# A change to a kernel

A Trainium2 kernel in Tile for eight cores. Each change is traced through the code before it is run; then its result is given, and at the end why.

## The inputs

From the reference program:

~~~python
D_MODEL = 1024
BATCH = 1
SEQ = 512
DEPTH = 1
HEAD_DIM = 64
NSA_HEADS = 8
NSA_KV_HEADS = 2
SWA_HEADS = 8
SWA_KV_HEADS = 2
N_HEADS = NSA_HEADS + SWA_HEADS
MIX_WIDTH = N_HEADS * HEAD_DIM
CMP_LEN = 32
CMP_STRIDE = 16
CMP_HIDDEN = 128
SEL_LEN = 64
N_SEL = 16
NSA_WINDOW = 512
NSA_Q_BLOCK = 64
SWA_WINDOW = 128
SWA_Q_BLOCK = 128
D_FF = 2816
CONV_W = 3
PLE_DIM = 256
RMS_EPS = 1e-6
NEG_INF = -1e30
FORCE_BONUS = 1e6
NSA_Q_W = NSA_HEADS * HEAD_DIM
NSA_KV_W = NSA_KV_HEADS * HEAD_DIM
NSA_GATE_W = 3 * NSA_HEADS
SWA_Q_W = SWA_HEADS * HEAD_DIM
SWA_KV_W = SWA_KV_HEADS * HEAD_DIM
IN_SPLITS = [NSA_Q_W] + [NSA_KV_W] * 6 + [NSA_GATE_W, SWA_Q_W, SWA_KV_W, SWA_KV_W]
IN_WIDTH = sum(IN_SPLITS)
IN_SPLIT_POINTS = [int(v) for v in np.cumsum(IN_SPLITS)[:-1]]
kernel_name = 'hybrid_nsa_swa_sink_convffn_block'
_drawn_inputs = setup_float32
def setup_float32(seed: int = 0) -> dict:
    key = jax.random.key(0)
    ks = jax.random.split(key, 24)
    f32 = jnp.float32
    L = DEPTH
    def nrm(k, shape, scale):
        return jax.random.normal(k, shape, f32) * scale
    def gain(k):
        return 1.0 + 0.02 * jax.random.normal(k, (L, D_MODEL), f32)
    return {
        'x': nrm(ks[0], (BATCH, SEQ, D_MODEL), 1.0),
        'p': nrm(ks[1], (DEPTH, BATCH, SEQ, PLE_DIM), 1.0),
        'attn_pre_g': gain(ks[2]),
        'w_in': nrm(ks[3], (L, D_MODEL, IN_WIDTH), D_MODEL ** -0.5),
        'cmp_pe_k': nrm(ks[4], (L, CMP_LEN, HEAD_DIM), 0.02),
        'cmp_w1_k': nrm(ks[5], (L, CMP_LEN * HEAD_DIM, CMP_HIDDEN), (CMP_LEN * HEAD_DIM) ** -0.5),
        'cmp_w2_k': nrm(ks[6], (L, CMP_HIDDEN, HEAD_DIM), CMP_HIDDEN ** -0.5),
        'cmp_pe_v': nrm(ks[7], (L, CMP_LEN, HEAD_DIM), 0.02),
        'cmp_w1_v': nrm(ks[8], (L, CMP_LEN * HEAD_DIM, CMP_HIDDEN), (CMP_LEN * HEAD_DIM) ** -0.5),
        'cmp_w2_v': nrm(ks[9], (L, CMP_HIDDEN, HEAD_DIM), CMP_HIDDEN ** -0.5),
        'sinks': nrm(ks[10], (L, SWA_HEADS), 1.0),
        'w_o': nrm(ks[11], (L, MIX_WIDTH, D_MODEL), MIX_WIDTH ** -0.5),
        'attn_post_g': gain(ks[12]),
        'mlp_pre_g': gain(ks[13]),
        'w_gate_up': nrm(ks[14], (L, D_MODEL, 2 * D_FF), D_MODEL ** -0.5),
        'conv_w': nrm(ks[15], (L, CONV_W, D_FF), CONV_W ** -0.5),
        'conv_b': nrm(ks[16], (L, D_FF), 0.01),
        'w_down': nrm(ks[17], (L, D_FF, D_MODEL), D_FF ** -0.5),
        'mlp_post_g': gain(ks[18]),
        'w_ple': nrm(ks[19], (L, PLE_DIM, D_MODEL), PLE_DIM ** -0.5),
        'w_ple_gate': nrm(ks[20], (L, D_MODEL, D_MODEL), D_MODEL ** -0.5),
    }
def setup_float32(seed=0):
    import zlib
    import numpy as np
    out = dict(_drawn_inputs(seed))
    spreads = {}
    factors = {'cmp_pe_k': 8.0,
     'cmp_pe_v': 6.058,
     'attn_post_g': 3.629,
     'mlp_pre_g': 3.42,
     'conv_b': 23.411,
     'mlp_post_g': 18.652}
    for name, (base, spread) in spreads.items():
        noise = np.random.default_rng([zlib.crc32(name.encode()), seed]).standard_normal(out[name].shape)
        drawn = base * np.exp(spread * noise) if base else spread * noise
        out[name] = __import__('jax').numpy.asarray(drawn.astype(out[name].dtype))
    for name, factor in factors.items():
        out[name] = (out[name] * factor).astype(out[name].dtype)
    return out
def setup_inputs():
    return {k: jnp.asarray(v).astype(jnp.bfloat16) for k, v in setup_float32(0).items()}
~~~

## The kernel

This version passes the check below.

~~~python
import numpy as np
import concourse.bass as bass
from concourse import mybir
from concourse.libnrt import PhysicalAddress, get_dma_mask_from_physical, logical_to_physical_core_id
from concourse.kernels.custom_comms.subchip_allgather import plan
from concourse.kernels.custom_comms.operand import DstId, remote_transfer
BF = mybir.dt.bfloat16
F32 = mybir.dt.float32
ACT = mybir.ActivationFunctionType
ALU = mybir.AluOpType
AX = mybir.AxisListType
G8 = [list(range(8))]
EPS = 1e-6
NEG = -1e30
def input_shard_spec():
    return {}
def _slopes():
    s = np.exp2(-8.0 * (np.arange(16, dtype=np.float64) + 1.0) / 16)
    return np.stack([s[8:], s[:8]], axis=1).astype(np.float32)
def kernel(tc, ins, outs):
    nc = tc.nc
    out = outs[0]
    R = nc.partition_id()
    g64 = (R // 4) * 64
    q4 = R % 4
    q2 = (R // 2) % 2
    slopes_d = nc.inline_tensor(_slopes(), name="slopes")
    x = ins["x"][0]
    w_in = ins["w_in"][0].rearrange("(c p) f -> p c f", p=128)
    with tc.sbuf_pool(name="const", bufs=1) as cp, \
         tc.sbuf_pool(name="work", bufs=2) as wp, \
         tc.psum_pool(name="ps", bufs=1) as pp:
        def sb(shape, dt, name, tag=None):
            return cp.tile(shape, dt, name=name, tag=tag or name)
        def mmps(name="mm"):
            return pp.tile([128, 512], F32, tag="mm", name=name, bufs=4)
        def tpps(name="tp"):
            return pp.tile([128, 1024], BF, tag="mm", name=name, bufs=4)
        def ops(name="o"):
            return pp.tile([128, 512], F32, tag="o", name=name, bufs=4)
        E = mybir.EngineType
        order = tc.manual_schedule(engines={E.PE, E.Activation, E.DVE, E.SP, E.Pool})
        order.__enter__()
        def gate(dma, ins):
            tc.add_manual_dep(dma.ins, ins.ins.name,
                              mybir.DependencyInfo(mybir.DependencyClass.Sync, mybir.DependencyReason.DATA), reason="load gate")
        epst = sb([128, 1], F32, "epst")
        nc.vector.memset(epst[:], EPS)
        dmy = sb([128, 1], F32, "dmy")
        def preload(func):
            nc.scalar.activation(dmy[:], epst[:], func)
        idb = sb([128, 128], BF, "idb")
        nc.gpsimd.memset(idb[:], 0.0)
        nc.gpsimd.affine_select(idb[:], idb[:], pattern=[[-1, 128]], base=0, channel_multiplier=1,
                                compare_op=ALU.not_equal, fill=1.0)
        idf = sb([128, 128], F32, "idf")
        nc.vector.tensor_copy(idf[:], idb[:])
        onesb = sb([128, 128], BF, "onesb")
        nc.vector.memset(onesb[:], 1.0)
        sel = sb([128, 16], BF, "sel")
        nc.gpsimd.tensor_copy(sel[:], idb[:, bass.ds(R * 16, 16)])
        stage = sb([24, 128], BF, "stage")
        preload(ACT.Sqrt)
        xn = sb([128, 4, 1024], BF, "xn", "xnhall")
        nc.sync.dma_start(out=xn[:, 0, :], in_=x[0:128, :])
        stg0 = sb([8, 128], BF, "stg0")
        nc.scalar.dma_start(out=stg0[:], in_=ins["attn_pre_g"][0].rearrange("(c p) -> c p", p=128))
        for i, nm in enumerate(["attn_post_g", "mlp_pre_g", "mlp_post_g"]):
            nc.gpsimd.dma_start(out=stage[i * 8:(i + 1) * 8, :], in_=ins[nm][0].rearrange("(c p) -> c p", p=128))
        for i in range(1, 4):
            nc.sync.dma_start(out=xn[:, i, :], in_=x[i * 128:(i + 1) * 128, :])
        wkv = sb([128, 8, 128], BF, "wkv")
        nc.sync.dma_start(out=wkv[:, :, 0:64], in_=w_in[:, :, bass.ds(1024 + 128 * q4 - 512 * q2 + g64, 64)])
        nc.sync.dma_start(out=wkv[:, :, 64:128], in_=w_in[:, :, bass.ds(512 + 128 * q4 + 1048 * q2 + g64, 64)])
        wq = sb([128, 8, 128], BF, "wq")
        nc.sync.dma_start(out=wq[:, :, 0:64], in_=w_in[:, :, bass.ds(R * 64, 64)])
        nc.sync.dma_start(out=wq[:, :, 64:128], in_=w_in[:, :, bass.ds(1304 + R * 64, 64)])
        wgt = sb([128, 8, 3], BF, "wgt")
        nc.sync.dma_start(out=wgt[:], in_=w_in[:, :, bass.ds(1280 + R * 3, 3)])
        w1 = sb([128, 2, 32, 128], BF, "w1", "w1fall")
        w1d = [ins[nm][0].rearrange("(l d) h -> d l h", d=64) for nm in ("cmp_w1_k", "cmp_w1_v")]
        nc.sync.dma_start(out=w1[64:128, 0], in_=w1d[0])
        w2 = sb([128, 2, 64], BF, "w2")
        nc.sync.dma_start(out=w2[:, 0, :], in_=ins["cmp_w2_k"][0])
        nc.sync.dma_start(out=w2[:, 1, :], in_=ins["cmp_w2_v"][0])
        cvs = sb([4, 352], BF, "cvs")
        nc.sync.dma_start(out=cvs[0:3, :], in_=ins["conv_w"][0, :, bass.ds(R * 352, 352)])
        nc.sync.dma_start(out=cvs[3:4, :], in_=ins["conv_b"][0:1, bass.ds(R * 352, 352)])
        pes = sb([32, 128], BF, "pes")
        nc.gpsimd.dma_start(out=pes[:, 0:64], in_=ins["cmp_pe_k"][0])
        nc.gpsimd.dma_start(out=pes[:, 64:128], in_=ins["cmp_pe_v"][0])
        slp = sb([128, 2], F32, "slp")
        nc.gpsimd.dma_start(out=slp[:], in_=slopes_d[bass.ds(R, 1), :].to_broadcast([128, 2]))
        cst = sb([128, 1], BF, "cst")
        nc.gpsimd.dma_start(out=cst[:], in_=ins["sinks"][0:1, bass.ds(R, 1)].to_broadcast([128, 1]))
        pn = sb([128, 4, 256], BF, "pn")
        wo = sb([128, 8, 1024], BF, "wo")
        wg = sb([128, 8, 704], BF, "wg")
        wgd = ins["w_gate_up"][0].rearrange("(c p) f -> p c f", p=128)
        wd = sb([128, 3, 1024], BF, "wd")
        wpl = sb([128, 2, 1024], BF, "wpl")
        kio = sb([128, 512], F32, "kio", "kmg")
        nc.gpsimd.iota(kio[:], pattern=[[1, 512]], base=-384, channel_multiplier=0, allow_small_or_imprecise_dtypes=True)
        pio = sb([128, 4], F32, "pio")
        nc.gpsimd.iota(pio[:], pattern=[[-128, 4]], base=0, channel_multiplier=1, allow_small_or_imprecise_dtypes=True)
        cio = sb([128, 4, 31], F32, "cio")
        nc.gpsimd.iota(cio[:], pattern=[[0, 4], [16, 31]], base=31, channel_multiplier=0, allow_small_or_imprecise_dtypes=True)
        mD = sb([128, 128], BF, "mD")
        nc.gpsimd.memset(mD[:], 0.0)
        nc.gpsimd.affine_select(mD[:], mD[:], pattern=[[1, 128]], base=0, channel_multiplier=-1, compare_op=ALU.is_ge, fill=NEG)
        mS = sb([128, 128], BF, "mS")
        nc.gpsimd.memset(mS[:], 0.0)
        nc.gpsimd.affine_select(mS[:], mS[:], pattern=[[-1, 128]], base=-1, channel_multiplier=1, compare_op=ALU.is_ge, fill=NEG)
        vld = sb([128, 4], F32, "vld")
        nc.gpsimd.memset(vld[:], 1.0)
        nc.gpsimd.affine_select(vld[:], vld[:], pattern=[[128, 4]], base=-31, channel_multiplier=1, compare_op=ALU.is_ge, fill=0.0)
        def warm(n):
            f = ops("warm")
            for _ in range(n):
                nc.tensor.matmul(f[:], lhsT=idb[:], rhs=idb[:].unsqueeze(1).to_broadcast([128, 4, 128]), start=True, stop=True)
        def fill(n, f):
            for _ in range(n):
                nc.tensor.matmul(f[:], lhsT=idb[:], rhs=idb[:].unsqueeze(1).to_broadcast([128, 4, 128]), start=True, stop=True)
        xt = sb([128, 8, 512], BF, "xt")
        ss = sb([128, 4], F32, "ss")
        ms = sb([128, 4], F32, "ms")
        rr = sb([128, 4], F32, "rr")
        gn = sb([128, 32], F32, "gn")
        junk = wp.tile([128, 1024], BF, name="junk", bufs=1)
        warm(4)
        gpb = tpps("gpb")
        nc.tensor.transpose(gpb[:, 0:8], stg0[:], idb[0:8, 0:8])
        nc.vector.tensor_copy(gn[:, 0:8], gpb[:, 0:8])
        for i in range(4):
            tp = tpps()
            tq = tpps("tq") if i == 3 else tp
            for c in range(8):
                nc.tensor.transpose((tq if c > 5 else tp)[:, c * 128:(c + 1) * 128], xn[:, i, c * 128:(c + 1) * 128], idb[:])
            nc.scalar.activation(junk[:], xn[:, i, :], ACT.Square, accum_out=ss[:, i:i + 1])
            src = tp[:].rearrange("p (c t) -> p c t", c=8)
            if i == 3:
                nc.scalar.activation(ms[:], ss[:], ACT.Sqrt, scale=1.0 / 1024, bias=epst[:])
                nc.vector.reciprocal(rr[:], ms[:])
            nd = 6 if i == 3 else 8
            nc.vector.tensor_tensor(xt[:, 0:nd, i * 128:(i + 1) * 128], src[:, 0:nd], gn[:, 0:nd].unsqueeze(2).to_broadcast([128, nd, 128]), op=ALU.mult)
            for c in range(nd, 8):
                nc.scalar.activation(xt[:, c, i * 128:(i + 1) * 128], tq[:, c * 128:(c + 1) * 128], ACT.Copy, scale=gn[:, c:c + 1])
        def proj(w):
            ps = mmps("prj")
            for c in range(8):
                nc.tensor.matmul(ps[:], lhsT=w[:, c, :], rhs=xt[:, c, :], start=(c == 0), stop=(c == 7))
            return ps
        kvg = sb([128, 4, 544], BF, "kvg")
        og = sb([64, 8, 128], BF, "og")
        hall = [sb([128, 8, 256], BF, f"hall{h}") for h in range(2)]
        rb2 = sb([128, 8, 64], F32, "rb2")
        YP = ((0, 1), (2, 3), (4, 5), (6,), (7,))
        ytmp = [sb([128, 8, len(cc_), 64], BF, f"ytmp{p}") for p, cc_ in enumerate(YP)]
        block = tc.collective(replica_groups=G8, shared_outs=[kvg[:, :, 0:512], og[:], hall[0][:], hall[1][:], rb2[:]] + [t[:] for t in ytmp], sems=10)
        cc = block.__enter__()
        sems = cc.sems
        kvps = ops("kvps")
        rps = ops("rps")
        gtp = ops("gtp")
        def gates(tiles):
            for i in tiles:
                for c in range(8):
                    nc.tensor.matmul(gtp[:, i * 3:(i + 1) * 3], lhsT=xt[:, c, i * 128:(i + 1) * 128], rhs=wgt[:, c, :],
                                     start=(c == 0), stop=(c == 7))
        for i in range(4):
            if i == 2:
                for t in range(4):
                    nc.tensor.matmul(rps[:, t * 128:(t + 1) * 128], lhsT=rr[:, t:t + 1].to_broadcast([128, 128]), rhs=idf[:], start=True, stop=True)
            for c in range(8):
                nc.tensor.matmul(kvps[:, i * 128:(i + 1) * 128], lhsT=wkv[:, c, :], rhs=xt[:, c, i * 128:(i + 1) * 128], start=(c == 0), stop=(c == 7))
        rbc = sb([128, 512], F32, "rbc")
        nc.scalar.copy(rbc[:], rps[:])
        preload(ACT.Exp)
        kv = sb([128, 512], BF, "kv")
        nc.vector.tensor_tensor(kv[:], kvps[:], rbc[:], op=ALU.mult)
        sem = sems[0]
        for arm in tc.SwitchCoreId([mybir.EngineType.Pool], n=256):
            me = plan(4, arm.node_id_4 & 1)[arm.pa.phys]
            for w in [me.writes[me.rank ^ k] for k in (2, 3, 1, 0)]:
                pa = PhysicalAddress.from_phys(w.dst)
                cc.remote_dma_fused([remote_transfer(dst_ids=[DstId(rid=pa.rid, pnc=pa.pnc)], dma_engine_mask=0xffff,
                                                     remote_sem=sem.sem, src=kv[:], dst=kvg[:, me.rank, 0:512])])
        cc.wait_inc(sem, 64, acquire=[kvg[:, :, 0:512]])
        tN = sb([128, 512], F32, "tN", "tng")
        nc.vector.tensor_scalar(tN[:], kio[:], slp[:, 0:1], None, op0=ALU.mult)
        nc.gpsimd.affine_select(tN[:], tN[:], pattern=[[-1, 512]], base=384, channel_multiplier=1, compare_op=ALU.is_ge, fill=NEG)
        tS = sb([128, 256], F32, "tS")
        nc.vector.tensor_scalar(tS[:], kio[:, 256:512], slp[:, 1:2], None, op0=ALU.mult)
        nc.gpsimd.affine_select(tS[:], tS[:], pattern=[[-1, 256]], base=128, channel_multiplier=1, compare_op=ALU.is_ge, fill=NEG)
        nc.gpsimd.affine_select(tS[:], tS[:], pattern=[[1, 256]], base=-1, channel_multiplier=-1, compare_op=ALU.is_ge, fill=NEG)
        tC = sb([128, 4, 31], F32, "tC")
        nc.vector.tensor_scalar(tC[:], cio[:], slp[:, 0:1], None, op0=ALU.mult)
        nc.gpsimd.affine_select(tC[:], tC[:], pattern=[[128, 4], [-16, 31]], base=-31, channel_multiplier=1, compare_op=ALU.is_ge, fill=NEG)
        bN = sb([128, 4], F32, "bN")
        nc.vector.tensor_scalar(bN[:], pio[:], slp[:, 0:1], None, op0=ALU.mult)
        bS = sb([128, 2], F32, "bS")
        nc.vector.tensor_scalar(bS[:], pio[:, 0:2], slp[:, 1:2], None, op0=ALU.mult)
        skq = sb([128, 2], F32, "skq")
        nc.vector.tensor_tensor(skq[:, 0:1], bS[:, 0:1], cst[:], op=ALU.add)
        g_ = nc.vector.tensor_scalar(skq[:, 1:2], skq[:, 0:1], -1.0, None, op0=ALU.mult)
        gate(nc.sync.dma_start(out=w1[64:128, 1], in_=w1d[1]), g_)
        nc.sync.dma_start(out=wo[0:64], in_=ins["w_o"][0, 0:512].rearrange("(r d) f -> d r f", d=64))
        nc.sync.dma_start(out=wo[64:128], in_=ins["w_o"][0, 512:1024].rearrange("(r d) f -> d r f", d=64))
        nc.sync.dma_start(out=pn[:], in_=ins["p"][0, 0].rearrange("(t p) d -> p t d", t=4))
        qT = sb([128, 512], BF, "qT")
        pep = tpps("pep")
        nc.tensor.transpose(pep[64:128, 0:32], pes[:, 0:64], idb[0:32, 0:32])
        nc.tensor.transpose(pep[64:128, 32:64], pes[:, 64:128], idb[0:32, 0:32])
        nc.vector.tensor_copy(kvg[64:128, 0:2, 512:544], pep[64:128, 0:64].rearrange("p (j l) -> p j l", j=2))
        ps = proj(wq)
        nc.vector.scalar_tensor_tensor(qT[:], ps[:], 0.125, rbc[:], op0=ALU.mult, op1=ALU.mult)
        gates(range(4))
        gt = sb([128, 4, 3], F32, "gt")
        nc.vector.tensor_tensor(gt[:], gtp[:, 0:12].rearrange("p (t j) -> p t j", t=4), rr[:].unsqueeze(2).to_broadcast([128, 4, 3]), op=ALU.mult)
        nc.scalar.activation(gt[:], gt[:], ACT.Tanh, scale=0.5)
        nc.gpsimd.tensor_scalar(gt[:], gt[:], 0.5, 0.5, op0=ALU.mult, op1=ALU.add)
        nc.gpsimd.tensor_tensor(gt[:, :, 0], gt[:, :, 0], vld[:], op=ALU.mult)
        nmf = sb([128, 4, 4], F32, "nmf")
        nmb = sb([128, 4, 4], BF, "nmb")
        jb = wp.tile([128, 512], BF, name="jb", bufs=1)
        vn = sb([128, 4, 3, 65], BF, "vn")
        nc.gpsimd.memset(vn[:, :, :, 64:65], 1.0)
        vc = sb([31, 65], BF, "vc")
        nc.gpsimd.memset(vc[:, 64:65], 1.0)
        ab = []
        for k in range(3):
            a = sb([128, 520], BF, f"a{k}")
            nc.gpsimd.memset(a[:, 0:8], 0.0)
            ab.append(a)
        QK = {1: (qT[0:64], kvg[0:64, 2]), 2: (qT[0:64], kvg[0:64, 0]), 3: (qT[64:128], kvg[64:128, 2])}
        def s_mm(ty, tiles, bank):
            q, k = QK[ty]
            off, res = 0, {}
            for i in tiles:
                j0 = 0 if ty < 3 else max(i - 1, 0)
                n = (i + 1 - j0) * 128
                nc.tensor.matmul(bank[:, off:off + n], lhsT=q[:, i * 128:(i + 1) * 128], rhs=k[:, j0 * 128:j0 * 128 + n], start=True, stop=True)
                res[i] = (bank, off, n)
                off += n
            return res
        def s_max(ty, i, where):
            bank, off, n = where
            tab = tN[:, 512 - n:512] if ty < 3 else tS[:, 256 - n:256]
            nc.vector.tensor_tensor_reduce(jb[:, 0:n], bank[:, off:off + n], tab, scale=-1.0, scalar=3e38 if ty < 3 else skq[:, 1:2],
                                           op0=ALU.add, op1=ALU.min, accum_out=nmf[:, ty, i:i + 1])
            if i == 3:
                nc.vector.tensor_copy(nmb[:, ty, :], nmf[:, ty, :])
        PT = {}
        class pass2:
            def __init__(self, ty, ds):
                self.ty, self.ds = ty, ds
                self.st = mmps("st")
                self.n, self.pos = 0, {}
                for d in ds:
                    self.pos[d] = self.n
                    self.n += 4 - d
            def scores(self):
                q, k = QK[self.ty]
                return [lambda c=(self.pos[d] + j) * 128, j=j, d=d: nc.tensor.matmul(
                            self.st[:, c:c + 128], lhsT=k[:, j * 128:(j + 1) * 128], rhs=q[:, (j + d) * 128:(j + d + 1) * 128],
                            start=(c == 0), stop=False) for d in self.ds for j in range(4 - d)]
            def cut(self):
                for d in self.ds:
                    msk = mD if d == 0 else (mS if self.ty == 3 else None)
                    if msk is not None:
                        nc.tensor.matmul(self.st[:, self.pos[d] * 128:(self.pos[d] + 4 - d) * 128], lhsT=idb[:],
                                         rhs=msk[:].unsqueeze(1).to_broadcast([128, 4 - d, 128]), start=False, stop=False)
            def shift(self):
                for d in self.ds:
                    for j in range(4 - d):
                        c = (self.pos[d] + j) * 128
                        nc.tensor.matmul(self.st[:, c:c + 128], lhsT=nmb[:, self.ty, j + d:j + d + 1].to_broadcast([128, 128]), rhs=idb[:],
                                         start=False, stop=(c == (self.n - 1) * 128))
            def expo(self):
                for d in self.ds:
                    n = (4 - d) * 128
                    pt = sb([128, 512], BF, f"pt{self.ty}{d}")
                    nc.scalar.activation(pt[:, 0:n], self.st[:, self.pos[d] * 128:self.pos[d] * 128 + n], ACT.Exp,
                                         bias=(bN if self.ty < 3 else bS)[:, d:d + 1])
                    PT[self.ty, d] = pt
        def zipped(*lists):
            for _, _, f in sorted((i / len(l), n, f) for n, l in enumerate(lists) for i, f in enumerate(l)):
                f()
        hid = [sb([128, 31], F32, f"hid{j}") for j in range(2)]
        hsq = [sb([128, 31], F32, f"hsq{j}") for j in range(2)]
        hb = [sb([128, 31], BF, f"hb{j}") for j in range(2)]
        hbias = sb([128, 2], F32, "hbias")
        def comp_hid(hp, j):
            src = kvg[64:128, j].rearrange("p (n l) -> p n l", l=16)
            return [lambda l=l: nc.tensor.matmul(hp[:, 0:33], lhsT=w1[64:128, j, l, :],
                                                 rhs=src[:, 0:33, l] if l < 16 else src[:, 1:34, l - 16],
                                                 start=(l == 0), stop=(l == 31)) for l in range(32)]
        def comp_in(hp, j):
            nc.scalar.copy(hbias[:, j:j + 1], hp[:, 32:33])
            nc.scalar.activation(hsq[j][:], hp[:, 0:31], ACT.Square, bias=hbias[:, j:j + 1])
            nc.scalar.activation(hid[j][:], hp[:, 0:31], ACT.Identity, bias=hbias[:, j:j + 1])
            nc.gpsimd.tensor_scalar(hsq[j][:], hsq[j][:], 0.044715, 1.0, op0=ALU.mult, op1=ALU.add)
            nc.gpsimd.tensor_tensor(hsq[j][:], hsq[j][:], hid[j][:], op=ALU.mult)
        def comp_out(j):
            nc.scalar.activation(hsq[j][:], hsq[j][:], ACT.Tanh, scale=0.7978845608028654)
            nc.gpsimd.tensor_scalar(hsq[j][:], hsq[j][:], 1.0, None, op0=ALU.add)
            nc.gpsimd.tensor_tensor(hb[j][:], hsq[j][:], hid[j][:], op=ALU.mult)
        def pv(ty, o, i):
            sl, vi = {1: (1, 0), 2: (2, 1), 3: (3, 2)}[ty]
            dd = range(i + 1) if ty < 3 else range(2 if i else 1)
            for d in dd:
                nc.tensor.matmul(o[:, i * 65:(i + 1) * 65], lhsT=PT[ty, d][:, (i - d) * 128:(i - d + 1) * 128],
                                 rhs=vn[:, i - d, vi, :], start=(d == 0), stop=(d == dd[-1]))
        def v4(o):
            return o[:, 0:260].rearrange("p (t e) -> p t e", t=4)
        onat = sb([128, 4, 128], BF, "onat")
        W = sb([128, 3, 4], F32, "W")
        acc = sb([128, 4, 64], F32, "acc")
        acc2 = sb([128, 4, 64], F32, "acc2")
        def weigh(ty, o, dst):
            nc.vector.reciprocal(W[:, ty, :], v4(o)[:, :, 64])
            nc.vector.tensor_tensor(W[:, ty, :], W[:, ty, :], gt[:, :, ty], op=ALU.mult)
            nc.vector.tensor_tensor(dst[:], v4(o)[:, :, 0:64], W[:, ty, :].unsqueeze(2).to_broadcast([128, 4, 64]), op=ALU.mult)
        warm(2)
        bA, bB, bC = mmps("s"), mmps("s"), mmps("s")
        xA, xB = ops("sx"), ops("sx")
        vtp = pp.tile([128, 1024], BF, tag="o", name="vtp", bufs=4)
        hp0 = ops("hp0")
        S1 = s_mm(1, (0, 2), bA)
        S3 = s_mm(3, (0, 1), xA)
        S1.update(s_mm(1, (1,), bB))
        S3.update(s_mm(3, (2, 3), xB))
        S1.update(s_mm(1, (3,), bC))
        for i in (0, 2, 1, 3):
            s_max(1, i, S1[i])
        zipped(comp_hid(hp0, 0))
        comp_in(hp0, 0)
        for i in range(4):
            nc.tensor.transpose(vtp[:, i * 128:(i + 1) * 128], kvg[:, 3, i * 128:(i + 1) * 128], idb[:])
        for i in range(4):
            nc.tensor.transpose(vtp[:, 512 + i * 64:512 + (i + 1) * 64], kvg[0:64, 1, i * 128:(i + 1) * 128], idb[0:64, 0:64])
        nc.scalar.copy(vn[:, :, 0::2, 0:64], vtp[:, 0:512].rearrange("p (t j d) -> p t j d", t=4, j=2))
        comp_out(0)
        for i in range(4):
            s_max(3, i, S3[i])
        st10 = pass2(1, (0,))
        zipped(st10.scores())
        st10.cut()
        b1, b0 = mmps("s"), mmps("s")
        S2 = s_mm(2, (1,), b1)
        fill(1, b0)
        S2.update(s_mm(2, (0, 2), b0))
        st10.shift()
        st10.expo()
        st11 = pass2(1, (1,))
        S2.update(s_mm(2, (3,), ops("s")))
        hp1 = ops("hp1")
        zipped(st11.scores())
        for i in (1, 0, 2, 3):
            s_max(2, i, S2[i])
        st11.shift()
        st11.expo()
        nc.tensor.matmul(hp0[0:64, 64:95], lhsT=w2[:, 0, :], rhs=hb[0][:], start=True, stop=True)
        kcT = sb([64, 31], BF, "kcT")
        nc.scalar.activation(kcT[:], hp0[0:64, 64:95], ACT.Copy, scale=0.5)
        st12 = pass2(1, (2, 3))
        st30 = pass2(3, (0,))
        zipped(st30.scores(), st12.scores())
        st12.shift()
        st30.cut()
        st30.shift()
        st12.expo()
        for i in range(4):
            nc.tensor.matmul(hp0[:, 192 + i * 31:192 + (i + 1) * 31], lhsT=qT[0:64, i * 128:(i + 1) * 128], rhs=kcT[:], start=True, stop=True)
        csf = sb([128, 4, 31], F32, "csf")
        nc.scalar.copy(csf[:].rearrange("p t n -> p (t n)"), hp0[:, 192:316])
        st30.expo()
        nc.gpsimd.tensor_tensor(csf[:], csf[:], tC[:], op=ALU.add)
        nc.vector.tensor_reduce(nmf[:, 0, :], csf[:], axis=AX.X, op=ALU.max)
        nc.gpsimd.tensor_tensor(csf[:], csf[:], nmf[:, 0, :].unsqueeze(2).to_broadcast([128, 4, 31]), op=ALU.subtract)
        st31 = pass2(3, (1,))
        st20 = pass2(2, (0,))
        st21 = pass2(2, (1,))
        st22 = pass2(2, (2, 3))
        zipped(st31.scores(), st20.scores())
        st31.cut()
        st31.shift()
        st31.expo()
        zipped(comp_hid(hp1, 1), st21.scores() + st22.scores())
        st20.cut()
        nc.vector.tensor_copy(hbias[:, 1:2], hp1[:, 32:33])
        nc.vector.tensor_scalar(hid[1][:], hp1[:, 0:31], hbias[:, 1:2], None, op0=ALU.add)
        nc.vector.tensor_tensor(hsq[1][:], hid[1][:], hid[1][:], op=ALU.mult)
        nc.vector.tensor_scalar(hsq[1][:], hsq[1][:], 0.044715, 1.0, op0=ALU.mult, op1=ALU.add)
        nc.vector.tensor_tensor(hsq[1][:], hsq[1][:], hid[1][:], op=ALU.mult)
        nc.scalar.copy(vn[:, :, 1, 0:64], vtp[:, 512:768].rearrange("p (t d) -> p t d", t=4))
        for t in (st20, st21, st22):
            t.shift()
            t.expo()
            if t is st20:
                nc.scalar.activation(hsq[1][:], hsq[1][:], ACT.Tanh, scale=0.7978845608028654)
                cpb = sb([128, 4, 31], BF, "cpb")
                nc.scalar.activation(cpb[:], csf[:], ACT.Exp)
                esk = sb([128, 4], F32, "esk")
                nc.scalar.activation(esk[:], nmb[:, 3, :], ACT.Exp, bias=skq[:, 0:1])
        oS = ops("oS")
        for i in range(4):
            pv(1, oS, i)
        nc.vector.scalar_tensor_tensor(hb[1][:], hsq[1][:], 1.0, hid[1][:], op0=ALU.add, op1=ALU.mult)
        weigh(1, oS, acc)
        oX = ops("oX")
        for i in range(4):
            pv(3, oX, i)
        nc.tensor.matmul(hp1[0:31, 128:192], lhsT=hb[1][:], rhs=w2[:, 1, :], start=True, stop=True)
        nc.vector.tensor_scalar(vc[:, 0:64], hp1[0:31, 128:192], 0.5, None, op0=ALU.mult)
        ctp = pp.tile([128, 1024], BF, tag="o", name="ctp", bufs=4)
        for i in range(4):
            nc.tensor.transpose(ctp[0:31, i * 128:(i + 1) * 128], cpb[:, i, :], idb[:])
        cpt = sb([31, 512], BF, "cpt")
        nc.scalar.copy(cpt[:], ctp[0:31, 0:512])
        nc.vector.tensor_tensor(esk[:], esk[:], v4(oX)[:, :, 64], op=ALU.add)
        nc.vector.reciprocal(esk[:], esk[:])
        for i in range(4):
            nc.scalar.activation(onat[:, i, 64:128], oX[:, i * 65:i * 65 + 64], ACT.Copy, scale=esk[:, i:i + 1])
        oC = ops("oC")
        for i in range(4):
            nc.tensor.matmul(oC[:, i * 65:(i + 1) * 65], lhsT=cpt[:, i * 128:(i + 1) * 128], rhs=vc[:], start=True, stop=True)
        weigh(0, oC, acc2)
        nc.gpsimd.tensor_tensor(acc[:], acc[:], acc2[:], op=ALU.add)
        oW = ops("oW")
        for i in range(4):
            pv(2, oW, i)
        nc.vector.reciprocal(W[:, 2, :], v4(oW)[:, :, 64])
        nc.vector.tensor_tensor(W[:, 2, :], W[:, 2, :], gt[:, :, 2], op=ALU.mult)
        for i in range(4):
            nc.vector.scalar_tensor_tensor(onat[:, i, 0:64], oW[:, i * 65:i * 65 + 64], W[:, 2, i:i + 1], acc[:, i, :], op0=ALU.mult, op1=ALU.add)
        own = mmps("own")
        ow = own[:].rearrange("p (c a t) -> p c a t", c=8, t=4)
        for c in range(8):
            for t in range(4):
                nc.tensor.matmul(ow[:, c, :, t], lhsT=xn[:, t, c * 128:(c + 1) * 128], rhs=sel[:], start=True, stop=True)
        ownp = mmps("ownp")
        ow = ownp[:, 0:128].rearrange("p (c a t) -> p c a t", c=2, t=4)
        for c in range(2):
            for t in range(4):
                nc.tensor.matmul(ow[:, c, :, t], lhsT=pn[:, t, c * 128:(c + 1) * 128], rhs=sel[:], start=True, stop=True)
        misc = tpps("misc")
        nc.tensor.transpose(misc[:, 0:24], stage[:], idb[0:24, 0:24])
        for k in range(3):
            n = 128 if k < 2 else 96
            nc.tensor.transpose(misc[0:n, 32 + 4 * k:36 + 4 * k], cvs[:, k * 128:k * 128 + n], idb[0:4, 0:4])
        cv = sb([128, 3, 4], F32, "cv")
        nc.scalar.copy(gn[:, 8:32], misc[:, 0:24])
        nc.scalar.copy(cv[:, 0:2].rearrange("p k j -> p (k j)"), misc[:, 32:40])
        nc.scalar.copy(cv[0:96, 2], misc[0:96, 40:44])
        xo = sb([128, 512], BF, "xo")
        nc.scalar.copy(xo[:], own[:])
        pT = sb([128, 2, 64], BF, "pT")
        nc.scalar.copy(pT[:].rearrange("p c t -> p (c t)"), ownp[:, 0:128])
        sem = sems[1]
        inc = cc.remote_dma_broadcast_einops(og[:], onat[:], remote_sem=sem, rearrange="R (S a) t c -> S (a t) R c")
        cc.wait_inc(sem, inc, acquire=[og[:]])
        preload(ACT.Sqrt)
        def bc(r, n=8):
            return r[:].unsqueeze(1).to_broadcast([128, n, 64])
        def v3(t):
            return t.rearrange("p (c t) -> p c t", t=64)
        def gb(lo, n=8):
            return gn[:, lo:lo + n].unsqueeze(2).to_broadcast([128, n, 64])
        GG = sb([128, 8], F32, "GG")
        nc.gpsimd.tensor_tensor(GG[:], gn[:, 8:16], gn[:, 16:24], op=ALU.mult)
        xoG = sb([128, 512], F32, "xoG", "tng")
        nc.gpsimd.tensor_tensor(v3(xoG[:]), v3(xo[:]), gb(16), op=ALU.mult)
        warm(1)
        otp = tpps("otp")
        for r in range(8):
            t_og = nc.tensor.transpose(otp[:, r * 64:(r + 1) * 64], og[:, r, :], idb[0:64, 0:64])
        d = nc.sync.dma_start(out=wg[:, :, 0:352], in_=wgd[:, :, bass.ds(R * 352, 352)])
        gate(d, t_og)
        nc.sync.dma_start(out=wg[:, :, 352:704], in_=wgd[:, :, bass.ds(2816 + R * 352, 352)])
        oT = sb([128, 8, 64], BF, "oT")
        nc.vector.tensor_copy(oT[:].rearrange("p r t -> p (r t)"), otp[:, 0:512])
        HS = (slice(0, 256), slice(256, 512))
        def tokmm(ps, w, rhs, nk):
            for c in range(8):
                for k in range(nk):
                    nc.tensor.matmul(ps[:, c * 64:(c + 1) * 64], lhsT=w[:, k, c * 128:(c + 1) * 128], rhs=rhs[:, k, :],
                                     start=(k == 0), stop=(k == nk - 1))
        def inv_rms(srcs, name, mid=None):
            sq = wp.tile([128, 512], BF, name="sq")
            sp = ops("sp")
            for h in range(2):
                nc.scalar.activation(sq[:, HS[h]], srcs[h], ACT.Square)
                for c in range(4 * h, 4 * h + 4):
                    nc.tensor.matmul(sp[:, 0:64], lhsT=onesb[:], rhs=sq[:, c * 64:(c + 1) * 64], start=(c == 0), stop=(c == 7))
            if mid:
                mid()
            m = sb([128, 64], F32, name + "m")
            nc.scalar.activation(m[:], sp[:, 0:64], ACT.Sqrt, scale=1.0 / 1024, bias=epst[:])
            r = sb([128, 64], F32, name)
            nc.vector.reciprocal(r[:], m[:])
            return r
        mx = [mmps(f"mx{h}") for h in range(2)]
        for c in range(8):
            for k in range(8):
                nc.tensor.matmul(mx[c // 4][:, (c % 4) * 64:(c % 4 + 1) * 64], lhsT=wo[:, k, c * 128:(c + 1) * 128], rhs=oT[:, k, :],
                                 start=(k == 0), stop=(k == 7))
        wpg = sb([128, 8, 1024], BF, "wpg", "wo")
        mgg = sb([128, 512], F32, "mgg", "kmg")
        def mk_mgg():
            for h in range(2):
                nc.vector.tensor_tensor(v3(mgg[:, HS[h]]), v3(mx[h][:, 0:256]), GG[:, 4 * h:4 * h + 4].unsqueeze(2).to_broadcast([128, 4, 64]), op=ALU.mult)
        r1 = inv_rms([mx[0][:, 0:256], mx[1][:, 0:256]], "r1", mk_mgg)
        x1 = sb([128, 512], F32, "x1")
        h2 = sb([128, 512], BF, "h2")
        warm(18)
        for h in range(2):
            nc.vector.tensor_tensor(v3(mgg[:, HS[h]]), v3(mgg[:, HS[h]]), bc(r1, 4), op=ALU.mult)
            nc.vector.tensor_tensor(h2[:, HS[h]], mgg[:, HS[h]], xoG[:, HS[h]], op=ALU.add)
            inc = cc.remote_dma_broadcast_einops(hall[h][:], h2[:, HS[h]], remote_sem=sems[2 + h], repeat="R p f -> S p R f")
        for h in range(2):
            nc.vector.tensor_tensor(v3(x1[:, HS[h]]), v3(mx[h][:, 0:256]), gb(8 + 4 * h, 4), op=ALU.mult)
        nc.vector.tensor_tensor(v3(x1[:]), v3(x1[:]), bc(r1), op=ALU.mult)
        nc.vector.tensor_tensor(x1[:], x1[:], xo[:], op=ALU.add)
        r2 = inv_rms([x1[:, HS[0]], x1[:, HS[1]]], "r2")
        preload(ACT.Gelu_apprx_tanh)
        inc2 = cc.remote_dma_broadcast_einops(rb2[:], r2[:], remote_sem=sems[4], repeat="R p f -> S p R f")
        cc.wait_inc(sems[2], inc, acquire=[hall[0][:]])
        cc.wait_inc(sems[3], inc, acquire=[hall[1][:]])
        cc.wait_inc(sems[4], inc2, acquire=[rb2[:]])
        rb2f = rb2[:].rearrange("p r t -> p (r t)")
        hv = [t[:].rearrange("p r (c t) -> p r c t", c=4) for t in hall]
        def gu(ps, col, m, cs):
            for c in cs:
                t = nc.tensor.matmul(ps[0:m, :], lhsT=wg[:, c, col:col + m], rhs=hv[c // 4][:, :, c % 4, :], start=(c == 0), stop=(c == 7))
            return t
        NF = (128, 128, 96)
        gk = []
        ges = []
        for k in range(3):
            n = NF[k]
            a = ab[k]
            gk.append(mmps(f"g{k}"))
            t_gu = gu(gk[k], k * 128, n, range(8))
            if k == 0:
                d = nc.sync.dma_start(out=wd[:, 0:2], in_=ins["w_down"][0, bass.ds(R * 352, 256)].rearrange("(k p) d -> p k d", p=128))
                gate(d, t_gu)
                nc.sync.dma_start(out=wd[0:96, 2], in_=ins["w_down"][0, bass.ds(R * 352 + 256, 96)])
                nc.sync.dma_start(out=wpl[:], in_=ins["w_ple"][0].rearrange("(c p) f -> p c f", p=128))
                for kk in range(2):
                    nc.sync.dma_start(out=wpg[:, 4 * kk:4 * kk + 4], in_=ins["w_ple_gate"][0, kk * 512:(kk + 1) * 512].rearrange("(c p) f -> p c f", p=128))
            nc.vector.tensor_tensor(a[0:n, 8:520], gk[k][0:n, :], rb2f[0:n, :], op=ALU.mult)
            src = a[0:n, 8 + 504:8 + 512].rearrange("p (s t) -> p s t", t=4)[:, :, 0:3]
            dst = a[0:n, 0:8].rearrange("p (s t) -> p s t", t=4)[:, :, 1:4]
            nc.vector.tensor_copy(dst, src)
            y = wp.tile([128, 512], F32, name="y")
            nc.scalar.activation(y[0:n], a[0:n, 8:520], ACT.Identity, scale=cv[0:n, k, 2:3], bias=cv[0:n, k, 3:4])
            nc.vector.scalar_tensor_tensor(y[0:n], a[0:n, 4:516], cv[0:n, k, 1:2], y[0:n], op0=ALU.mult, op1=ALU.add)
            nc.vector.scalar_tensor_tensor(y[0:n], a[0:n, 0:512], cv[0:n, k, 0:1], y[0:n], op0=ALU.mult, op1=ALU.add)
            ge = wp.tile([128, 512], F32, name="ge", bufs=3)
            nc.scalar.activation(ge[0:n], y[0:n], ACT.Gelu_apprx_tanh)
            nc.gpsimd.tensor_tensor(ge[0:n], ge[0:n], rb2f[0:n, :], op=ALU.mult)
            ges.append(ge)
        aas = []
        for k in range(3):
            n = NF[k]
            pu = mmps(f"u{k}")
            gu(pu, 352 + k * 128, n, range(8))
            aa = sb([128, 512], BF, f"aa{k}")
            nc.vector.tensor_tensor(aa[0:n], pu[0:n, :], ges[k][0:n], op=ALU.mult)
            aas.append(aa)
        ych = [ops(f"y{c}") for c in range(3)] + [mmps(f"y{c}") for c in range(3, 6)]
        yb = sb([128, 8, 512], BF, "yb", "xnhall")
        def down(c, k):
            n = 128 if k < 2 else 96
            nc.tensor.matmul(ych[c][:], lhsT=wd[0:n, k, c * 128:(c + 1) * 128], rhs=aas[k][0:n, :], start=(k == 0), stop=(k == 2))
        for k in range(2):
            for c in range(6):
                down(c, k)
        for c in range(8):
            if c >= 6:
                ych.append(mmps(f"y{c}"))
                down(c, 0)
                down(c, 1)
            down(c, 2)
            if c == 7:
                nc.vector.tensor_copy(yb[:, c, 0:256], ych[c][:, 0:256])
                nc.scalar.copy(yb[:, c, 256:512], ych[c][:, 256:512])
            elif c % 2:
                nc.vector.tensor_copy(yb[:, c, :], ych[c][:])
            else:
                nc.scalar.copy(yb[:, c, :], ych[c][:])
            for p, cs_ in enumerate(YP):
                if cs_[-1] == c:
                    inc = cc.remote_dma_broadcast_einops(ytmp[p][:], yb[:, cs_[0]:c + 1, :], remote_sem=sems[5 + p], rearrange="R p c (S q) -> S p R c q")
        for p in range(5):
            cc.wait_inc(sems[5 + p], inc, acquire=[ytmp[p][:]])
        block.__exit__(None, None, None)
        preload(ACT.Sqrt)
        ep = ops("ep")
        tokmm(ep, wpl, pT, 2)
        eh = sb([128, 512], F32, "eh")
        nc.vector.tensor_scalar(eh[:], ep[:], 0.5, None, op0=ALU.mult)
        yp = [mmps(f"yp{h}") for h in range(2)]
        for p, cs_ in enumerate(YP):
            o = (cs_[0] % 4) * 64
            for r in range(8):
                nc.tensor.matmul(yp[cs_[0] // 4][:, o:o + 64 * len(cs_)], lhsT=idb[:], rhs=ytmp[p][:, r].rearrange("p c t -> p (c t)"),
                                 start=(cs_[0] % 4 == 0 and r == 0), stop=(cs_[-1] % 4 == 3 and r == 7))
        yg = sb([128, 512], F32, "yg")
        def mk_yg():
            for h in range(2):
                nc.vector.tensor_tensor(v3(yg[:, HS[h]]), v3(yp[h][:, 0:256]), gb(24 + 4 * h, 4), op=ALU.mult)
        r3 = inv_rms([yp[0][:, 0:256], yp[1][:, 0:256]], "r3", mk_yg)
        preload(ACT.Tanh)
        x2b = sb([128, 512], BF, "x2b")
        x2 = sb([128, 512], F32, "x2")
        warm(4)
        for h in range(2):
            nc.vector.tensor_tensor(v3(yg[:, HS[h]]), v3(yg[:, HS[h]]), bc(r3, 4), op=ALU.mult)
            nc.vector.tensor_tensor(x2b[:, HS[h]], yg[:, HS[h]], x1[:, HS[h]], op=ALU.add)
        nc.gpsimd.tensor_tensor(x2[:], yg[:], x1[:], op=ALU.add)
        gp = [mmps(f"gp{h}") for h in range(2)]
        def gpm(h, k0):
            for k in range(k0, k0 + 4):
                for c in range(4):
                    nc.tensor.matmul(gp[h][:, c * 64:(c + 1) * 64], lhsT=wpg[:, k, (4 * h + c) * 128:(4 * h + c + 1) * 128],
                                     rhs=x2b[:, k * 64:(k + 1) * 64], start=(k == 0 and c == 0), stop=(k == 7 and c == 3))
        gpm(0, 0)
        gpm(1, 0)
        gpm(0, 4)
        gpm(1, 4)
        th = sb([128, 512], F32, "th")
        ob = sb([128, 512], BF, "ob")
        fo = sb([128, 512], BF, "fo")
        od = out[0].rearrange("(t r a) (h f) -> h a t r f", t=4, r=8, h=2)
        with tc.collective(replica_groups=G8, shared_outs=[yb[:]], sems=2) as cc:
            sems = cc.sems
            for h in range(2):
                nc.scalar.activation(th[:, HS[h]], gp[h][:, 0:256], ACT.Tanh, scale=0.5)
            for h in range(2):
                s = HS[h]
                P = slice(h * 64, h * 64 + 64)
                nc.vector.scalar_tensor_tensor(th[:, s], th[:, s], 1.0, eh[:, s], op0=ALU.add, op1=ALU.mult)
                nc.vector.tensor_tensor(ob[:, s], th[:, s], x2[:, s], op=ALU.add)
                fps = tpps("fps")
                for c in range(4):
                    nc.tensor.transpose(fps[P, c * 128:(c + 1) * 128], ob[:, h * 256 + c * 64:h * 256 + (c + 1) * 64], idb[:])
                nc.scalar.copy(fo[P, :], fps[P, 0:512])
                for arm in tc.SwitchCoreId([mybir.EngineType.Pool], n=256):
                    r = arm.logical % 8
                    dst = logical_to_physical_core_id(arm.logical - r, arm.node_id_4 & 1, trn_type="TRN2")
                    mask = get_dma_mask_from_physical(arm.pa.phys, dst)
                    pa = PhysicalAddress.from_phys(dst)
                    cc.remote_dma_fused([remote_transfer(dst_ids=[DstId(rid=pa.rid, pnc=pa.pnc)], dma_engine_mask=mask,
                                                         remote_sem=sems[h].sem, src=fo[P, :], dst=yb[P, r, :])])
                    if h == 1 and r == 0:
                        for g in range(2):
                            cc.wait_inc(sems[g], 4 * 16 + 4 * 8, acquire=[yb[g * 64:g * 64 + 64]])
        od = out[0].rearrange("(t r a) (h f) -> h a t r f", t=4, r=8, h=2)
        for h in range(2):
            for t in range(4):
                (nc.sync if t % 2 else nc.scalar).dma_start(out=od[h, :, t], in_=yb[h * 64 + t:h * 64 + 64:4])
        order.__exit__(None, None, None)
~~~

## The check

Each version is built for the chip and then run in the instruction-level simulator with its race detector on. The run must end, and the outputs must be finite and agree with the reference within bounds. A version can fail by a data race, a semaphore race, a deadlock, NaN or inf, wrong values, a read of memory that it has not written, or a refusal by the build. The simulator fills memory that was never written with NaN and refuses most reads of bytes that still belong to an earlier tile. Tile gives a tile its slot at its first write; tiles of one tag take their slots in the order in which the code first writes them, while other ready work may be reordered; a deadlock over slots is found when the kernel is built.

## Change 1, to the kernel above

~~~diff
--- before.py
+++ after.py
@@ -571,6 +571,7 @@
             aas.append(aa)
         ych = [ops(f"y{c}") for c in range(3)] + [mmps(f"y{c}") for c in range(3, 6)]
         yb = sb([128, 8, 512], BF, "yb", "xnhall")
+        res = [sb([128, 4, 512], BF, f"res{h}") for h in range(2)]
         def down(c, k):
             n = 128 if k < 2 else 96
             nc.tensor.matmul(ych[c][:], lhsT=wd[0:n, k, c * 128:(c + 1) * 128], rhs=aas[k][0:n, :], start=(k == 0), stop=(k == 2))
@@ -633,8 +634,7 @@
         th = sb([128, 512], F32, "th")
         ob = sb([128, 512], BF, "ob")
         fo = sb([128, 512], BF, "fo")
-        od = out[0].rearrange("(t r a) (h f) -> h a t r f", t=4, r=8, h=2)
-        with tc.collective(replica_groups=G8, shared_outs=[yb[:]], sems=2) as cc:
+        with tc.collective(replica_groups=G8, shared_outs=[res[0][:], res[1][:]], sems=2) as cc:
             sems = cc.sems
             for h in range(2):
                 nc.scalar.activation(th[:, HS[h]], gp[h][:, 0:256], ACT.Tanh, scale=0.5)
@@ -642,7 +642,8 @@
                 s = HS[h]
                 P = slice(h * 64, h * 64 + 64)
                 nc.vector.scalar_tensor_tensor(th[:, s], th[:, s], 1.0, eh[:, s], op0=ALU.add, op1=ALU.mult)
-                nc.vector.tensor_tensor(ob[:, s], th[:, s], x2[:, s], op=ALU.add)
+                nc.vector.tensor_tensor(ob[:, s].rearrange("p (c t a) -> p c a t", c=4, t=4), th[:, s].rearrange("p (c a t) -> p c a t", c=4, t=4),
+                                        x2[:, s].rearrange("p (c a t) -> p c a t", c=4, t=4), op=ALU.add)
                 fps = tpps("fps")
                 for c in range(4):
                     nc.tensor.transpose(fps[P, c * 128:(c + 1) * 128], ob[:, h * 256 + c * 64:h * 256 + (c + 1) * 64], idb[:])
@@ -652,13 +653,14 @@
                     dst = logical_to_physical_core_id(arm.logical - r, arm.node_id_4 & 1, trn_type="TRN2")
                     mask = get_dma_mask_from_physical(arm.pa.phys, dst)
                     pa = PhysicalAddress.from_phys(dst)
-                    cc.remote_dma_fused([remote_transfer(dst_ids=[DstId(rid=pa.rid, pnc=pa.pnc)], dma_engine_mask=mask,
-                                                         remote_sem=sems[h].sem, src=fo[P, :], dst=yb[P, r, :])])
+                    for t in range(4):
+                        cc.remote_dma_fused([remote_transfer(dst_ids=[DstId(rid=pa.rid, pnc=pa.pnc)], dma_engine_mask=mask, remote_sem=sems[h].sem,
+                                                             src=fo[h * 64 + t * 16:h * 64 + t * 16 + 16, :], dst=res[h][r * 16:r * 16 + 16, t, :])])
                     if h == 1 and r == 0:
                         for g in range(2):
-                            cc.wait_inc(sems[g], 4 * 16 + 4 * 8, acquire=[yb[g * 64:g * 64 + 64]])
-        od = out[0].rearrange("(t r a) (h f) -> h a t r f", t=4, r=8, h=2)
+                            cc.wait_inc(sems[g], 4 * (4 * 16 + 4 * 8), acquire=[res[g][:]])
+        od = out[0].rearrange("(t p) (h f) -> h p t f", t=4, h=2)
         for h in range(2):
-            for t in range(4):
-                (nc.sync if t % 2 else nc.scalar).dma_start(out=od[h, :, t], in_=yb[h * 64 + t:h * 64 + 64:4])
+            for u in range(2):
+                (nc.sync if u else nc.scalar).dma_start(out=od[h, :, 2 * u:2 * u + 2], in_=res[h][:, 2 * u:2 * u + 2, :])
         order.__exit__(None, None, None)
~~~

### Trace

1. Hunks in order.
   - (a) Adds `res`, two tiles `[128, 4, 512]` bf16 with tags `res0` and `res1`.
   - (b) Drops an early `od` and changes `shared_outs` from `yb[:]` to the two `res` tiles; `sems=2` stays.
   - (c) Writes `ob` in column order (c t a) in place of (c a t).
   - (d) Splits each remote transfer into four of 16 partitions, into `res[h][r*16:r*16+16, t, :]`.
   - (e) The wait becomes `4 * (4 * 16 + 4 * 8)`, acquiring `res[g][:]`.
   - (f) The output view becomes `(t p) (h f) -> h p t f`, with two local DMAs per half.

2. Space. Each `res` tile takes 4*512*2 = 4096 bytes per partition, so growth is 8192. The large const tiles are xnhall 8192, w1fall 16384, wo 16384, wg 11264, wd 6144, wpl 4096, xt 8192, kvg 4352, hall 8192, ytmp 8192 and ten `pt` tiles at 10240. With all the rest and 15360 for the work pool, the old total is about 173440 bytes, and the new one about 181632. The Trainium skill's SBUF page gives about 208 KiB usable, 212992 bytes. About 30 KiB remain, so space is not the issue.

3. Does the permuted `ob` write have legal operands? `ob[:, s]` has 256 columns, so c=4, t=4 gives a=16. The view c a t has steps 64, 1, 16. Both inputs, `th` and `x2`, are split as (c a t) with steps 64, 4, 1. All three are `[128, 4, 16, 4]`, three free dimensions. The operands lie in SBUF and start at partition 0. These output steps do not matter for SBUF legality. The write is legal, only slower.

4. Does the permutation carry the right tokens? Own columns come from `ow[:, c, :, t]` with `(c a t)`: column c*64 + a*4 + t is token t*128 + R*16 + a. After the write, `ob` column c*64 + t*16 + a holds that token.
   - The transpose reads 64 contiguous columns into partitions h*64 + t*16 + a, and features c*128 onward.
   - First trip, h=0, t=0: `fo[0:16]` is tokens R*16 + a.
   - Middle, h=0, t=2: `fo[32:48]` is tokens 256 + R*16 + a.
   - Last, h=1, t=3: `fo[112:128]`.
   - For rank 5, t=2, the destination is `res[h][80:96, 2, :]`, and the output view places partition p at row t*128 + p, that is 256 + 80 + a. The values on the gathering core are right.

5. Are all bytes of `res` on the gathering core covered? Ranks 0 to 7 fill partitions r*16 to r*16+15, and t covers 0 to 3, each with 512 features. That is 128 by 4 by 512 per half. Complete, with no overlap.

6. Semaphore count. The old wait was 4*16 + 4*8 = 96 for one transfer from each of eight senders, four with 16 engines in the mask and four with 8. Each sender now issues four with the same mask on the same `sems[h]`. The total is 4*96 = 384, which equals the new constant. Sixteen rows divide by 16 and by 8. Can a partial subset meet 384? No: 384 is the whole sum, so all 32 transfers must have finished. Each half has its own semaphore. The wait is exact. Whether the builder limits a wait of this size is not in the printed lines.

7. Source slices. `fo[h*64 + t*16 : +16]` is written by `nc.scalar.copy(fo[P, :], fps[P, 0:512])` before the arm; half 1 touches other partitions than half 0. Tile's dependency on `fo` orders the transfers behind the copy. The start partition of 16 is a DMA matter, not a compute operand, so the quadrant rules do not reach it.

8. Output DMAs on the gathering core: `od[h, :, 2*u:2*u+2]` is `[128, 2, 512]`, as is `res[h][:, 2*u:2*u+2, :]`. Four DMAs write disjoint parts of `out`. The acquire on `res[g][:]` orders them behind the wait.

9. Who writes `res` on the other cores? The question arises because the arm fixes the destination: `dst = logical_to_physical_core_id(arm.logical - r, ...)`, which is always the rank 0 core of the group. For arm.logical = 5, r = 5 and dst is core 0; for 7 it is core 0 as well. No transfer lands in `res` on ranks 1 to 7. Search for a local writer of `res`: the name appears at the allocation, in `shared_outs`, as `dst`, in `acquire`, and as `in_` of the output DMAs. No memset, copy or load writes it locally.

10. Do ranks 1 to 7 read it? The last loop, `for h in range(2): for u in range(2): ... dma_start(out=od..., in_=res[h]...)`, stands outside the switch over cores. Every core executes it. The only `r == 0` condition guards the wait. So rank 3, say, reads `res[0][:, 0:2, :]`, 128 partitions of memory that nothing has written.

11. Was this so before? Formerly `in_` was `yb`, tag xnhall, and every core writes all of `yb` itself: `nc.scalar.copy(yb[:, c, :], ...)` and its vector twin cover c = 0 to 7, the last in two halves. Ranks 1 to 7 then stored finite down-projection partials. Irrelevant, but written. The new tag `res0`/`res1` has no earlier occupant and no writer there, so the simulator's NaN fill is what the DMA reads and stores to that core's `out`.

12. Could anything shield this? `shared_outs` declares a remote target; the printed lines do not show that it fills bytes. The acquire lies only in the rank 0 arm and names a wait, not data. The remaining escape is that nothing inspects the other cores' reads or outputs; the old values there were not the reference, so only rank 0's output can be compared by value. Whether finiteness is examined there is not printed.

13. Weighing. Layout, token order, coverage and counts on rank 0 all close. The one fault found is on ranks 1 to 7: four DMAs per core read `res`, never written, on every schedule. The likely failure is that unwritten read, with NaN in those cores' outputs as its other face. A pass remains possible if only rank 0 is inspected.

Verdict before the run: it reads memory that it has not written, or goes out of bounds (chance of passing: 33 in 100).

### Result

The version read memory that it had not written, or went out of bounds.

~~~text
concourse.bass_interp.WorkerFailure: Worker process crashed during simulation: 2 (exit code 1), 3 (exit code 1), 4 (exit code 1), 5 (exit code 1), 6 (exit code 1), 7 (exit code 1)
Worker 2 raised RuntimeError: Attempt to read data for sbuf tensor res0_2046 (id: 121) accessed memory that's uninitialized
(The other workers' errors are in this exception's `raised`, and on stderr.)
~~~

## Trying a fix

Steps 9 to 11 found this fault. Workers 2 to 7 crash, and worker 2 names `res0_2046`, the tile `res[0]`; worker 1 is not listed. Only rank 0 receives data, yet every core stores `res`, the `shared_outs` tile that replaced the locally written `yb`. A repair must write both halves locally before the second collective.

~~~diff
--- before.py
+++ after.py
@@ -573,4 +573,6 @@
         yb = sb([128, 8, 512], BF, "yb", "xnhall")
         res = [sb([128, 4, 512], BF, f"res{h}") for h in range(2)]
+        for h in range(2):
+            nc.gpsimd.memset(res[h][:], 0.0)
         def down(c, k):
             n = 128 if k < 2 else 96
~~~

Every byte of both `res` tiles is then written on every core, so the stores read zeros on ranks 1 to 7 and gathered data on rank 0. Space is unchanged. The new risk is rank 0's memset racing with arriving writes, but `yb` was also written locally before it served as a shared output, and that passed. The total of 384 and the token order close; a fault on rank 0 hidden by the crash remains possible. Chance of passing: 86 in 100.

The patched version passed the check.

The run confirms that two local memsets end the unwritten read and the race detector reports no race between rank 0's memset and the arriving writes; the patched version was not run on a chip. It cures that read at the price of two more Pool instructions, and ranks 1 to 7 still store, now zeros. "A repair must write both halves locally" is too strong: storing only on rank 0 would also end the read.

## Why change 1 failed

The deciding rule is the stated check: a version fails by a read of memory that it has not written, on any core, whether or not the bytes carry a result. `wait_inc` under `r == 0` is a declaration and writes no byte.

Before the change the source was `yb`, which each core had filled through its `yb[:, c, :]` copies. On ranks 1 to 7 those bytes were partial sums, so by the code their outputs carry no result. A chip would probably store leftover bytes there without harming rank 0's result (not run).

The trace in hindsight. The verdict before the run was right. Steps 9 and 10 decided it: no writer of `res` on ranks 1 to 7, and a reader on all of them. The message lists workers 2 to 7 only; the code gives ranks 1 to 7 the same read. Step 11's "the simulator's NaN fill is what the DMA reads and stores" is false: the message shows the read itself refused with a RuntimeError. Step 13's "NaN in those cores' outputs as its other face" falls with it, as the run stopped at the read.

The result settles part of step 12's doubt: reads on cores other than rank 0 are inspected. Step 6 inferred the mask split from the old constant, since the mask function is not printed; the patched version keeps 4*96 = 384 and passes.

To carry over. When a gather's destination moves from a buffer that every core had filled to a new tile, check who writes that tile on the cores that receive nothing, and whether the final store still runs there.
